# A change to a kernel

A Trainium2 kernel in Tile. Each change is traced through the code before it is run; then its result is given, and at the end why.

## The inputs

From the reference program:

~~~python
D_MODEL = 1024
BATCH = 1
SEQ = 512
DEPTH = 2
HG_HEADS = 4
HG_DK = 128
HG_DV = 128
HG_CHUNK = 64
HG_QK = HG_HEADS * HG_DK
HG_W = HG_HEADS * HG_DV
SG_GROUPS = 4
SG_CHUNK = 128
SG_W = 512
SG_GW = SG_W // SG_GROUPS
AT_QHEADS = 8
AT_KVHEADS = 2
AT_HD = 64
AT_WINDOW = 128
AT_BLOCK = 128
AT_W = AT_QHEADS * AT_HD
AT_KVW = AT_KVHEADS * AT_HD
ROPE_THETA = 10000.0
N_BRANCH = 3
EPS = 1e-6
N_IN = 3 * HG_QK + 2 * HG_W + 3 * SG_W + 2 * AT_W + 2 * AT_KVW + N_BRANCH * D_MODEL
kernel_name = 'hybrid_hgrn2_gmlp_swa_gated_block'
_drawn_inputs = setup_inputs
def setup_inputs(seed: int = 0) -> dict:
    key = jax.random.key(seed)
    ks = jax.random.split(key, 16)
    f32 = jnp.float32
    nrm = lambda k, shape, scale: jax.random.normal(k, shape, f32) * scale
    return {
        'x': jax.random.normal(ks[0], (BATCH, SEQ, D_MODEL), f32),
        'w_in': nrm(ks[1], (DEPTH, D_MODEL, N_IN), D_MODEL ** -0.5),
        'norm_gain': 1.0 + nrm(ks[2], (DEPTH, D_MODEL), 0.02),
        'lb_logits': nrm(ks[3], (DEPTH, 2 * HG_QK), 1.0),
        'hg_norm_gain': 1.0 + nrm(ks[4], (DEPTH, HG_HEADS, HG_DV), 0.02),
        'sg_ln_gain': 1.0 + nrm(ks[5], (DEPTH, SG_W), 0.02),
        'sg_ln_bias': nrm(ks[6], (DEPTH, SG_W), 0.02),
        'w_spatial': nrm(ks[7], (DEPTH, SG_GROUPS, SG_CHUNK, SG_CHUNK), SG_CHUNK ** -0.5),
        'b_spatial': 1.0 + nrm(ks[8], (DEPTH, SG_GROUPS, SG_CHUNK), 0.02),
        'q_norm_gain': 1.0 + nrm(ks[9], (DEPTH, AT_HD), 0.02),
        'k_norm_gain': 1.0 + nrm(ks[10], (DEPTH, AT_HD), 0.02),
        'sink_logits': nrm(ks[11], (DEPTH, AT_QHEADS), 0.5),
        'w_branch_a': nrm(ks[12], (DEPTH, HG_W, D_MODEL), HG_W ** -0.5),
        'w_branch_b': nrm(ks[13], (DEPTH, SG_W, D_MODEL), SG_W ** -0.5),
        'w_branch_c': nrm(ks[14], (DEPTH, AT_W, D_MODEL), AT_W ** -0.5),
        'w_out': nrm(ks[15], (DEPTH, D_MODEL, D_MODEL), D_MODEL ** -0.5),
    }
def setup_inputs(seed=0):
    import zlib
    import numpy as np
    out = dict(_drawn_inputs(seed))
    spreads = {}
    factors = {'hg_norm_gain': 6.476,
     'sg_ln_gain': 8.0,
     'sg_ln_bias': 8.0,
     'b_spatial': 8.0,
     'q_norm_gain': 8.0,
     'k_norm_gain': 8.0,
     'sink_logits': 8.0}
    for name, (base, spread) in spreads.items():
        noise = np.random.default_rng([zlib.crc32(name.encode()), seed]).standard_normal(out[name].shape)
        drawn = base * np.exp(spread * noise) if base else spread * noise
        out[name] = __import__('jax').numpy.asarray(drawn.astype(out[name].dtype))
    for name, factor in factors.items():
        out[name] = (out[name] * factor).astype(out[name].dtype)
    return out
~~~

## The kernel

This version passes the check below.

~~~python
import numpy as np
import concourse.bass as bass
from concourse import mybir
from concourse.masks import make_identity
F32 = mybir.dt.float32
F32R = mybir.dt.float32r
I32 = mybir.dt.int32
AF = mybir.ActivationFunctionType
ALU = mybir.AluOpType
AX = mybir.AxisListType.X
PSUM = bass.MemoryType.PSUM
P = 128
D = 1024
T = 512
L = 2
NT = T // P
KT = D // P
H = 4
EPS = 1e-6
NEG = -3.0e38
GC1 = 0.044715
GC2 = 2.0 * 0.7978845608028654
C_QA, C_FF, C_FB, C_IA, C_ZA = 0, 512, 1024, 1536, 2048
C_UB, C_VB, C_ZB = 2560, 3072, 3584
C_QC, C_KV, C_ZC = 4096, 4608, 4864
C_GA, C_GB, C_GC = 5376, 6400, 7424
R_LNG, R_LNB, R_BS, R_GQ, R_GQS, R_GK, R_GKS, R_SINK, R_LEN = 0, 512, 1024, 1536, 1600, 1664, 1728, 1792, 1800
V_LB, V_HG, V_LEN = 0, 16, 24
def weight_plan():
    plan = []
    def nat(c):
        plan.append(("n", c, 0))
        plan.append(("n", c, 1))
    for c in (C_QC, C_QC + 256):
        nat(c)
    for g in range(2):
        plan.append(("z", g))
    nat(C_KV)
    for g in range(2, 4):
        plan.append(("z", g))
    for c in (C_IA, C_IA + 256):
        nat(c)
    for h in range(H):
        for c in (C_QA, C_FF, C_FB, C_ZA):
            plan.append(("t", c + P * h))
    for br, cg in ((2, C_GC), (0, C_GA), (1, C_GB)):
        if br == 0:
            nat(C_VB)
            nat(C_VB + 256)
            for g in range(4):
                plan.append(("t", C_UB + P * g))
                plan.append(("t", C_ZB + P * g))
        for j in range(KT):
            plan.append(("t", cg + P * j))
            if j % 2 == 0:
                plan.append(("b", br, j))
    for u in range(4):
        plan.append(("o", u, 0))
        plan.append(("o", u, 1))
    return plan
PLAN = weight_plan()
NW = len(PLAN)
def pack_weights(w_in, wa, wb, wc, wo):
    out = np.empty((L * NW, P, 1024), w_in.dtype)
    for l in range(L):
        wi = w_in[l].reshape(KT, P, -1)
        wcp = wc[l].reshape(2, 4, 64, D).transpose(1, 0, 2, 3)
        br = [w.reshape(4, P, D) for w in (wa[l], wb[l], wcp)]
        w2 = wo[l].reshape(KT, P, D)
        for i, it in enumerate(PLAN):
            if it[0] == "t":
                blk = wi[:, :, it[1] : it[1] + P]
            elif it[0] == "z":
                g = C_ZC + it[1] * 64
                blk = np.concatenate([wi[:, :, g : g + 64], wi[:, :, g + 256 : g + 320]], axis=2)
            elif it[0] == "n":
                blk = wi[4 * it[2] : 4 * it[2] + 4, :, it[1] : it[1] + 256]
            elif it[0] == "b":
                w = br[it[1]]
                j = it[2]
                blk = np.concatenate([w[:, :, j * P : (j + 1) * P], w[:, :, (j + 1) * P : (j + 2) * P]], axis=0)
            else:
                blk = w2[4 * it[2] : 4 * it[2] + 4, :, it[1] * 256 : it[1] * 256 + 256]
            out[l * NW + i] = blk.transpose(1, 0, 2).reshape(P, 1024)
    return out
def custom(tile, off, dims):
    a = tile[:]
    return bass.AP(a.tensor, a.offset + off, [list(a.ap[0])] + [list(d) for d in dims])
def hybrid_kernel(tc, x, wpk, brow, gainb, pvec, wsp, trig, amask, imask, out):
    nc = tc.nc
    from contextlib import ExitStack
    with ExitStack() as es:
        cp = es.enter_context(tc.tile_pool(name="const", bufs=1))
        wp = es.enter_context(tc.tile_pool(name="wts", bufs=4))
        sb = es.enter_context(tc.tile_pool(name="work", bufs=2))
        pp = es.enter_context(tc.tile_pool(name="psum", bufs=3, space=PSUM))
        dp = es.enter_context(tc.tile_pool(name="spill", bufs=1, space=bass.MemoryType.DRAM))
        build(nc, tc, cp, wp, sb, pp, dp, x, wpk, brow, gainb, pvec, wsp, trig, amask, imask, out)
N_RAW, N_HI, N_LO = 4, 4, 4
N_M4, N_T2, N_PM, N_PS = 19, 8, 3, 5
def build(nc, tc, cp, wp, sb, pp, dp, x, wpk, brow, gainb, pvec, wsp, trig, amask, imask, out):
    V, S, G, E = nc.vector, nc.scalar, nc.gpsimd, nc.tensor
    cnt = [0]
    def nm(s):
        cnt[0] += 1
        return f"{s}_{cnt[0]}"
    def m4(shape=(P, 1024), dt=F32):
        return sb.tile(list(shape), dt, name=nm("m4"), tag="m4", bufs=N_M4)
    def t2(shape=(P, 512), dt=F32):
        return sb.tile(list(shape), dt, name=nm("t2"), tag="t2", bufs=N_T2)
    def small(n):
        return sb.tile([P, n], F32, name=nm("sm"), tag="small", bufs=24)
    def ps_main(shape=(P, 512)):
        return pp.tile(list(shape), F32, name=nm("pm"), tag="pm", bufs=N_PM)
    def ps_side(shape=(P, 512), dt=F32):
        return pp.tile(list(shape), dt, name=nm("ps"), tag="ps", bufs=N_PS)
    wstate = {"loaded": 0, "conv": 0}
    raws, his, los = {}, {}, {}
    def w_load_to(i):
        while wstate["loaded"] < min(i, L * NW):
            k = wstate["loaded"]
            t = wp.tile([P, 1024], F32, name=nm("wr"), tag="wr", bufs=N_RAW)
            pin(nc.sync.dma_start(t, wpk[k]))
            raws[k] = t
            wstate["loaded"] += 1
    def w_conv_to(i, order=None):
        while wstate["conv"] < min(i, L * NW):
            k = wstate["conv"]
            w_load_to(k + 1)
            r = raws.pop(k)
            hi = wp.tile([P, 1024], F32R, name=nm("wh"), tag="wh", bufs=N_HI)
            lo = wp.tile([P, 1024], F32R, name=nm("wl"), tag="wl", bufs=N_LO)
            split(r, hi, lo, order)
            his[k], los[k] = hi, lo
            wstate["conv"] += 1
    def split(src, hi_dst, lo_dst, order=None):
        a = S.copy(hi_dst, src)
        b = V.tensor_tensor(lo_dst, src, hi_dst.bitcast(F32), ALU.subtract)
        if order is not None:
            order(a)
            order(b)
    pin = tc.keep_in_program_order
    wi = [0]
    def w_next():
        i = wi[0]
        wi[0] += 1
        w_conv_to(i + 1)
        return his[i], los[i]
    def w_ahead(n):
        w_conv_to(wi[0] + n)
        w_load_to(wi[0] + n + N_RAW)
    def x_tile(src, tb):
        t = m4()
        pin(nc.sync.dma_start(t, src[tb * P : (tb + 1) * P, :]))
        return t
    def load_gain(l):
        t = m4()
        pin(nc.sync.dma_start(t, gainb[l].partition_broadcast(P)))
        return t
    xt = [x_tile(x, 0)]
    w_load_to(1)
    gain = load_gain(0)
    w_load_to(2)
    xt += [x_tile(x, tb) for tb in range(1, NT)]
    x1 = dp.tile([T, D], F32, name="x1")
    touch = small(1)
    V.memset(touch, 0.0)
    S.activation(touch, touch, AF.Sigmoid)
    ident = cp.tile([P, P], F32, name="ident")
    make_identity(nc, ident)
    identr = cp.tile([P, P], F32R, name="identr")
    V.tensor_copy(identr, ident)
    warm = ps_side()
    for _ in range(32):
        E.matmul(warm[:, :P], ident, ident, start=True, stop=True)
    def rstd(ss, n, scale, eng):
        v, y, a = small(n), small(n), small(n)
        eng.tensor_scalar(v, ss, scale, EPS, ALU.mult, ALU.add)
        eng.tensor_scalar(y.bitcast(I32), v.bitcast(I32), -0.5, float(0x5F3759DF), ALU.mult, ALU.add)
        eng.tensor_scalar_mul(v, v, -0.5)
        for _ in range(3):
            eng.tensor_tensor(a, y, y, ALU.mult)
            eng.tensor_tensor(a, a, v, ALU.mult)
            eng.scalar_tensor_tensor(y, a, 1.5, y, ALU.add, ALU.mult)
        return y
    def rope_row(l):
        rr = cp.tile([P, R_LEN - R_GQ], F32, name=nm("rr"), tag="rr", bufs=1)
        pin(nc.sync.dma_start(rr, brow[l, R_GQ:].partition_broadcast(P)))
        return rr
    def rope_tables(rr):
        tabs = cp.tile([P, 4, NT, 64], F32, name=nm("tabs"), tag="tabs", bufs=1)
        for i, sc in enumerate((0.125, 0.125, 1.0, 1.0)):
            gb = rr[:, 64 * i : 64 * i + 64].unsqueeze(1).broadcast_to((P, NT, 64))
            pin(V.scalar_tensor_tensor(tabs[:, i], trg[:, i % 2], sc, gb, ALU.mult, ALU.mult))
        return tabs
    def gate_consts(l, eng):
        br = cp.tile([P, R_GQ], F32, name=nm("br"), tag="br", bufs=1)
        eng.dma_start(br, brow[l, :R_GQ].partition_broadcast(P))
        ws = cp.tile([P, 4, P], F32, name=nm("ws"), tag="ws", bufs=1)
        eng.dma_start(ws, wsp[l])
        return br, ws
    class Prelude:
        def __init__(self, gain):
            self.gain = gain
            self.xs = {}
            self.r = {}
            self.hth = sb.tile([P, KT, T], F32R, name=nm("hth"), tag="hth", bufs=1)
            self.htl = sb.tile([P, KT, T], F32R, name=nm("htl"), tag="htl", bufs=1)
        def stats(self, tbs, eng, order=None):
            n = len(tbs)
            ss = small(n)
            for i, tb in enumerate(tbs):
                self.xs[tb] = m4()
                a = S.activation(self.xs[tb], xt[tb], AF.Square, accum_out=ss[:, i : i + 1])
                if order is not None:
                    order(a)
            r = rstd(ss, n, 1.0 / D, eng)
            for i, tb in enumerate(tbs):
                self.r[tb] = r[:, i : i + 1]
        def scale(self, tbs):
            for tb in tbs:
                V.scalar_tensor_tensor(self.xs[tb], xt[tb], self.r[tb], self.gain, ALU.mult, ALU.mult)
        def turn(self, tb, order=None):
            for half in range(2):
                pt = ps_side((P, 4, P))
                for k in range(4):
                    kk = half * 4 + k
                    E.transpose(pt[:, k, :], self.xs[tb][:, kk * P : (kk + 1) * P], ident)
                ks, ts = slice(4 * half, 4 * half + 4), slice(tb * P, (tb + 1) * P)
                split(pt, self.hth[:, ks, ts], self.htl[:, ks, ts], order)
    pre = Prelude(gain)
    pre.stats([0], V, pin)
    w_conv_to(1, pin)
    pre.scale([0])
    w_conv_to(2, pin)
    pre.stats([1], V, pin)
    pre.turn(0, pin)
    pre.scale([1])
    w_conv_to(3, pin)
    pre.turn(1, pin)
    w_conv_to(4, pin)
    pre.stats([2, 3], V, pin)
    trg = cp.tile([P, 2, NT, 64], F32, name="trg")
    pin(nc.sync.dma_start(trg, trig))
    rr = rope_row(0)
    w_load_to(N_RAW)
    am = cp.tile([P, 3 * P], F32, name="am")
    nc.sync.dma_start(am, amask)
    im = cp.tile([P, 5, 32], I32, name="im")
    nc.sync.dma_start(im, imask)
    pvc = cp.tile([P, V_LEN], F32, name="pvc")
    nc.sync.dma_start(pvc, pvec)
    lb = cp.tile([P, L, 8], F32, name="lb")
    oml = cp.tile([P, L, 8], F32, name="oml")
    def lower_bounds():
        lg = pvc[:, V_LB : V_LB + 16].rearrange("p (l c) -> p l c", l=L)
        mx = small(8)
        V.tensor_tensor(mx, lg[:, 0, :], lg[:, 1, :], ALU.max)
        ex = cp.tile([P, L, 8], F32, name="ex")
        for l in range(L):
            V.tensor_tensor(ex[:, l, :], lg[:, l, :], mx, ALU.subtract)
        S.activation(ex, ex, AF.Exp)
        den = small(8)
        V.tensor_tensor(den, ex[:, 0, :], ex[:, 1, :], ALU.add)
        rden = small(8)
        V.reciprocal(rden, den)
        for l in range(L):
            V.tensor_tensor(ex[:, l, :], ex[:, l, :], rden, ALU.mult)
        V.tensor_tensor(lb[:, 0, :], ex[:, 0, :], ex[:, 0, :], ALU.subtract)
        cs = small(8)
        V.tensor_tensor(cs, ex[:, 0, :], ex[:, 1, :], ALU.add)
        V.tensor_tensor(lb[:, 1, :], cs, ex[:, 0, :], ALU.subtract)
        V.tensor_scalar_max(lb, lb, 0.0)
        V.tensor_scalar(oml, lb, -1.0, 1.0, ALU.mult, ALU.add)
    def nat_pair(units, hth, htl, pair, mid=None):
        po = ps_main((P, 2, 256))
        for k in range(2):
            if k == 1 and mid is not None:
                mid()
            tb = 2 * pair + k
            n = 0
            for kt in range(8):
                wh, wl = units[kt // 4]
                o = (kt % 4) * 256
                lh = hth(kt, tb)
                ll = htl(kt, tb)
                for a, b in ((lh, wh), (ll, wh), (lh, wl)):
                    E.matmul(po[:, k, :], a, b[:, o : o + 256], start=n == 0, stop=n == 23)
                    n += 1
        return po
    def t_block(wh, wl, o, mvh, mvl, nk, mid=None):
        po = ps_main()
        n = 0
        for kt in range(nk):
            if kt == nk // 2 and mid is not None:
                mid()
            a = wh[:, o + kt * P : o + (kt + 1) * P]
            b = wl[:, o + kt * P : o + (kt + 1) * P]
            for s, m in ((a, mvh(kt)), (a, mvl(kt)), (b, mvh(kt))):
                E.matmul(po, s, m, start=n == 0, stop=n == 3 * nk - 1)
                n += 1
        return po
    sides = []
    credit = [0.0]
    turn = [0]
    WIDTH = 2
    def step(waiting):
        act = [g for g in sides[:WIDTH] if g not in waiting]
        if not act:
            return None
        turn[0] += 1
        g = act[turn[0] % len(act)]
        try:
            c = next(g)
        except StopIteration:
            sides.remove(g)
            return 0.0
        if c is None:
            waiting.append(g)
            return 0.0
        return c
    def advance(us):
        credit[0] += us
        waiting = []
        while sides and credit[0] > 0:
            c = step(waiting)
            if c is None:
                break
            credit[0] -= c
        credit[0] = min(credit[0], 2.0 * us if sides else 0.0)
    def flush(upto=()):
        while sides and (not upto or any(u in sides for u in upto)):
            step([])
        credit[0] = min(credit[0], 0.0)
    for l in range(L):
        hth, htl = pre.hth, pre.htl
        hg = pvc[:, V_HG + 4 * l : V_HG + 4 * l + 4]
        def hnat(t):
            return lambda kt, tb: t[:, kt, tb * P : (tb + 1) * P]
        def htok(t):
            return lambda kt: t[:, kt, :]
        hN = (hnat(hth), hnat(htl))
        hT = (htok(hth), htok(htl))
        def yget(ts):
            return lambda kt: ts[kt // 2][:, kt % 2, :]
        def ytiles():
            return [m4((P, 2, T), F32R) for _ in range(2)], [m4((P, 2, T), F32R) for _ in range(2)]
        def between(us, extra):
            if extra is not None:
                extra()
            advance(us)
        def nat_units(handlers, us, mids=()):
            n = len(handlers)
            u = []
            for pair in range(2):
                for i in range(n):
                    if pair == 0:
                        u.append((w_next(), w_next()))
                    extra = mids[i] if pair == 0 and i < len(mids) else None
                    po = nat_pair(u[i], *hN, pair, lambda: between(us, extra))
                    if pair == 1:
                        w_ahead(i + 1)
                    handlers[i](pair, po)
                    advance(us)
        def main_t():
            po = t_block(*w_next(), 0, *hT, KT, lambda: advance(2.6))
            w_ahead(1)
            return po
        qt = [None] * NT
        ktt = []
        vC = t2((P, NT, P))
        def norm_rope(src, nh, it, pair):
            w = 2 * nh * 64
            s4 = src.rearrange("p b (h d) -> p b h d", d=64)
            sq, a, b = t2(), t2(), t2()
            S.activation(sq[:, :w].rearrange("p (b n) -> p b n", b=2), src, AF.Square)
            a4 = a[:, :w].rearrange("p (b h d) -> p b h d", b=2, d=64)
            b4 = b[:, :w].rearrange("p (b h d) -> p b h d", b=2, d=64)
            tC = tabs[0][:, it, 2 * pair : 2 * pair + 2, :].unsqueeze(2).broadcast_to((P, 2, nh, 64))
            tS = tabs[0][:, it + 1, 2 * pair : 2 * pair + 2, :].unsqueeze(2).broadcast_to((P, 2, nh, 64))
            V.tensor_tensor(a4, s4, tC, ALU.mult)
            V.tensor_tensor(b4[:, :, :, 0:32], s4[:, :, :, 32:64], tS[:, :, :, 0:32], ALU.mult)
            V.tensor_tensor(b4[:, :, :, 32:64], s4[:, :, :, 0:32], tS[:, :, :, 32:64], ALU.mult)
            ss = small(2 * nh)
            V.tensor_reduce(ss, sq[:, :w].rearrange("p (h d) -> p h d", d=64), AX, ALU.add)
            V.tensor_tensor(a[:, :w], a[:, :w], b[:, :w], ALU.add)
            r = rstd(ss, 2 * nh, 1.0 / 64, V)
            return a[:, :w].rearrange("p (h d) -> p h d", d=64), r.unsqueeze(2).broadcast_to((P, 2 * nh, 64))
        def rope_q(u, pair, po):
            q8, r = norm_rope(po, 4, 0, pair)
            yield 3.0
            yield None
            V.tensor_tensor(q8, q8, r, ALU.mult)
            qn = m4((P, 8, P), F32R)
            split(q8, qn[:, :, 0:64], qn[:, :, 64:128])
            yield None
            yield None
            yield None
            yield None
            yield None
            yield None
            for k in range(2):
                tb = 2 * pair + k
                if qt[tb] is None:
                    qt[tb] = m4((P, 8, P), F32R)
                pt = ps_side((P, 4, P), F32R)
                for i in range(4):
                    E.transpose(pt[:, i, :], qn[:, 4 * k + i, :], identr)
                S.copy(qt[tb][:, 4 * u : 4 * u + 4, :], pt.bitcast(F32))
            yield 0.5
        def rope_k(pair, po):
            S.copy(vC[:, 2 * pair : 2 * pair + 2, :], po[:, :, 128:256])
            k4, r = norm_rope(po[:, :, 0:128], 2, 2, pair)
            yield 1.5
            yield None
            V.tensor_tensor(k4, k4, r, ALU.mult)
            k8 = k4.unsqueeze(2).broadcast_to((P, 4, 2, 64))
            kn = m4((P, 2, 4, 2, 64), F32R)
            split(k8, kn[:, 0], kn[:, 1])
            yield None
            yield None
            if not ktt:
                ktt.extend((m4((P, 2, T), F32R), m4((P, 2, T), F32R)))
            for hl in range(2):
                pt = ps_side((P, 4, P), F32R)
                for i in range(4):
                    E.transpose(pt[:, i, :], kn[:, hl, i].rearrange("p a d -> p (a d)"), identr)
                dst = ktt[hl][:, :, 2 * pair * P : 2 * (pair + 1) * P].rearrange("p h (b t) -> p b h t", b=2)
                S.copy(dst, pt.bitcast(F32).rearrange("p (b h) t -> p b h t", b=2))
            yield 0.5
        def begin(g):
            next(g)
            sides.append(g)
        def do_q(u):
            return lambda pair, po: begin(rope_q(u, pair, po))
        def do_kv(pair, po):
            begin(rope_k(pair, po))
        def attention(qb):
            k0, k1 = max(qb - 1, 0), min(qb + 2, NT)
            nkb = k1 - k0
            nk = nkb * P
            off = (k0 - qb + 1) * P
            rc, dn, mxs, m, esk = small(8), small(8), small(8), small(8), small(8)
            sms = []
            for h in range(8):
                g = h // 4
                if h % 2 == 0:
                    sm2 = m4((P, 2, nk))
                sms.append(sm2[:, h % 2, :])
                sp = ps_side()
                E.matmul(sp[:, :nk], qt[qb][:, h, :], ktt[0][:, g, k0 * P : k1 * P], start=True, stop=False)
                E.matmul(sp[:, :nk], qt[qb][:, h, :], ktt[1][:, g, k0 * P : k1 * P], start=False, stop=True)
                V.tensor_tensor_reduce(
                    sms[h], sp[:, :nk], am[:, off : off + nk], 1.0, NEG, ALU.add, ALU.max, mxs[:, h : h + 1]
                )
                yield 0.5
                if h == 3:
                    yield None
            V.tensor_tensor(m, mxs, sink, ALU.max)
            V.tensor_tensor(esk, sink, m, ALU.subtract)
            V.tensor_scalar_mul(m, m, -1.0)
            for h in range(8):
                S.activation(sms[h], sms[h], AF.Exp, bias=m[:, h : h + 1], accum_out=dn[:, h : h + 1])
            S.activation(esk, esk, AF.Exp)
            V.tensor_tensor(dn, dn, esk, ALU.add)
            V.reciprocal(rc, dn)
            yield 0.5
            yield None
            for h in range(8):
                V.tensor_scalar_mul(sms[h], sms[h], rc[:, h : h + 1])
            yield 2.0
            yield None
            po = ps_side((P, 4, P))
            pes = {}
            for kb in range(nkb + 1):
                if kb < nkb:
                    for g in range(2):
                        pt = ps_side((P, 4, P))
                        for i in range(4):
                            E.transpose(pt[:, i, :], sms[4 * g + i][:, kb * P : (kb + 1) * P], ident)
                        pes[kb, g] = t2((P, 4, P))
                        S.copy(pes[kb, g], pt)
                if kb > 0:
                    for g in range(2):
                        E.matmul(
                            po[64 * g : 64 * g + 64],
                            vC[:, k0 + kb - 1, 64 * g : 64 * g + 64],
                            pes[kb - 1, g],
                            start=kb == 1,
                            stop=kb == nkb,
                            tile_position=(0, 64 * g),
                        )
                yield 0.0
                yield None
            o = t2((P, 4, P))
            qs = slice(qb * P, (qb + 1) * P)
            for i in range(2):
                V.tensor_tensor(o[:, 2 * i : 2 * i + 2], po[:, 2 * i : 2 * i + 2], szc[i][:, :, qs], ALU.mult)
                split(o[:, 2 * i : 2 * i + 2], yCh[i][:, :, qs], yCl[i][:, :, qs])
            yield 1.5
        def rest_of_prelude():
            for tb in (2, 3):
                pre.turn(tb)
        def second_half():
            pre.scale([2, 3])
            tabs.append(rope_tables(rr))
        tabs = []
        sink = rr[:, R_SINK - R_GQ : R_SINK - R_GQ + 8]
        nat_units([do_q(0), do_q(1)], 2.6, (second_half, rest_of_prelude))
        szc = [m4((P, 2, T)) for _ in range(2)]
        for g in range(4):
            if g == 2:
                nat_units([do_kv], 2.6)
                if l == 0:
                    lower_bounds()
            po = main_t()
            sg = t2()
            S.activation(sg, po, AF.Sigmoid)
            V.tensor_tensor(szc[g // 2][:, g % 2, :], po, sg, ALU.mult)
            advance(2.6)
        flush()
        yCh, yCl = ytiles()
        att = [attention(qb) for qb in range(NT)]
        sides.extend(att)
        vA = [m4((P, 2, 512)) for _ in range(2)]
        def do_ia(u):
            def f(pair, po):
                S.copy(vA[pair][:, :, u * 256 : (u + 1) * 256], po)
            return f
        nat_units([do_ia(0), do_ia(1)], 2.6)
        yAh, yAl = ytiles()
        br, ws = gate_consts(l, nc.sync)
        def gates(po, d, h, ff, kd):
            sf, sk = t2(), t2()
            S.activation(sf, po, AF.Sigmoid)
            S.activation(sk, po, AF.Sigmoid, scale=-1.0)
            c = 4 * d + h
            o, b = oml[:, l, c : c + 1], lb[:, l, c : c + 1]
            V.tensor_scalar(ff[:, 1 - d, :], sf, o, b, ALU.mult, ALU.add)
            V.tensor_scalar_mul(kd[:, d, :], sk, o)
        def gla(h, q, ff, kd, sz):
            ksum = t2()
            V.tensor_tensor(ksum, kd[:, 0, :], kd[:, 1, :], ALU.add)
            qd = m4((P, 2, T))
            V.tensor_tensor(qd, ff, q.unsqueeze(1).broadcast_to((P, 2, T)), ALU.mult)
            cb = ps_side((P, 4, 4, 32))
            pc = sb.tile([P, 4, 32], F32, name=nm("pc"), tag="pc", bufs=2)
            pm = m4((P, 4, 256))
            def q_op(t0, m):
                if m < 32:
                    return custom(qd, t0, ([2 * m, 16 // m], [T + m, 2], [1, m]))
                return qd[:, (t0 // m) & 1, t0 : t0 + min(m, P)]
            def k_mix(m):
                kx = t2()
                S.copy(
                    kx.rearrange("p (g b m) -> p g b m", b=2, m=m), custom(kd, 0, ([2 * m, nb // 2], [T + m, 2], [1, m]))
                )
                return kx
            def k_op(t0, m):
                return kd[:, (t0 // m) & 1, t0 : t0 + min(m, P)]
            def compact(slot, kk, qq):
                for j in range(16):
                    p0 = 32 * (j % 4)
                    E.matmul(
                        cb[p0 : p0 + 32, slot, j // 4, :], kk(32 * j), qq(32 * j),
                        start=True, stop=True, tile_position=(0, p0),
                    )
            def diag_dst(off, n):
                return custom(pm, off, ([512, 2], [384, 2], [1, n]))
            m, lvl, nb = 1, 0, T
            kx = k_mix(m)
            yield 1.5
            yield None
            compact(0, lambda t: ksum[:, t : t + 32], lambda t: q[:, t : t + 32])
            V.tensor_copy(pc, cb[:, 0])
            while m < 256:
                if m <= 8:
                    slot = (lvl + 1) % 4
                    compact(slot, lambda t: kx[:, t : t + 32], lambda t: q_op(t, m))
                    V.copy_predicated(pc, im[:, lvl, :].unsqueeze(1).broadcast_to((P, 4, 32)), cb[:, slot])
                elif m <= 32:
                    if m == 16:
                        dg = ps_side((P, 4, P))
                    for j in range(16):
                        jq = j if m == 16 else j ^ 1
                        p0, f0 = 32 * (j % 4), 32 * (jq % 4)
                        E.matmul(
                            dg[p0 : p0 + 32, j // 4, f0 : f0 + 32],
                            kx[:, 32 * j : 32 * j + 32] if m == 16 else k_op(32 * j, m),
                            q_op(32 * jq, m),
                            start=True, stop=True, tile_position=(0, p0),
                        )
                elif m == 64:
                    for j in range(8):
                        p0, f0 = 64 * (j % 2), 64 * ((j ^ 1) % 2)
                        E.matmul(
                            dg[p0 : p0 + 64, j // 2, f0 : f0 + 64], k_op(64 * j, m), q_op(64 * (j ^ 1), m),
                            start=True, stop=True, tile_position=(0, p0),
                        )
                    S.copy(diag_dst(0, P), dg.rearrange("p (a b) t -> p a b t", a=2))
                    for qu in range(4):
                        pr = slice(32 * qu, 32 * qu + 32)
                        V.copy_predicated(
                            diag_dst(32 * qu, 32)[pr],
                            im[pr, 4, :].unsqueeze(1).unsqueeze(1).broadcast_to((32, 2, 2, 32)),
                            pc[pr].rearrange("p (a b) t -> p a b t", a=2),
                        )
                else:
                    l128 = ps_side((P, 4, P))
                    for c in range(4):
                        E.matmul(l128[:, c, :], k_op(P * c, m), q_op(P * (c ^ 1), m), start=True, stop=True)
                    S.copy(
                        custom(pm, 128, ([512, 2], [128, 2], [1, P])), l128.rearrange("p (a b) t -> p a b t", a=2)
                    )
                ng = nb // 2
                fv = ff.rearrange("p s (g b) -> p s g b", b=2)
                for side in range(2):
                    for t, d in ((qd, side), (kd, 1 - side)):
                        v = t[:, side, :].rearrange("p (g b m) -> p g b m", b=2, m=m)[:, :, side, :]
                        f = fv[:, d, :, 1 - side]
                        V.tensor_tensor(v, v, f.unsqueeze(2).broadcast_to((P, ng, m)), ALU.mult)
                if m < 128:
                    ffn = sb.tile([P, 2, ng], F32, name=nm("f2"), tag="f2", bufs=2)
                    V.tensor_tensor(ffn, fv[:, :, :, 0], fv[:, :, :, 1], ALU.mult)
                    ff = ffn
                m *= 2
                nb //= 2
                lvl += 1
                if m <= 16:
                    kx = k_mix(m)
                yield 1.8
                yield None
            kt = ps_side((P, 4, P))
            for c in range(4):
                E.transpose(kt[:, c, :], k_op(P * c, m), ident)
            kts = t2((P, 4, P))
            S.copy(kts, kt)
            yield None
            st = ps_side((P, 2, P))
            for hf in range(2):
                for c in range(2):
                    E.matmul(
                        st[:, hf, :], kts[:, 2 * hf + c, :], vA[hf][:, c, h * P : (h + 1) * P], start=c == 0, stop=c == 1
                    )
            sts = t2((P, 2, P))
            S.copy(sts, st)
            yield None
            po = ps_side((P, 4, P))
            for t in range(4):
                hf = t // 2
                for c in range(2):
                    E.matmul(
                        po[:, t, :],
                        pm[:, 2 * hf + c, (t % 2) * P : (t % 2 + 1) * P],
                        vA[hf][:, c, h * P : (h + 1) * P],
                        start=c == 0,
                        stop=False,
                    )
                E.matmul(po[:, t, :], q_op(P * t, m), sts[:, 1 - hf, :], start=False, stop=True)
            y = t2((P, 4, P))
            S.activation(y, po, AF.Square)
            ss = small(4)
            V.tensor_reduce(ss, y, AX, ALU.add)
            r = rstd(ss, 4, 1.0 / P, V)
            yield 0.7
            yield None
            yield None
            V.tensor_tensor(y, po, r.unsqueeze(2).broadcast_to((P, 4, P)), ALU.mult)
            yield 0.7
            yield None
            pt = ps_side()
            for t in range(4):
                E.transpose(pt[:, t * P : (t + 1) * P], y[:, t, :], ident)
            yf = t2()
            V.tensor_tensor(yf, pt, sz, ALU.mult)
            split(yf, yAh[h // 2][:, h % 2, :], yAl[h // 2][:, h % 2, :])
            yield 1.5
        glas = []
        for h in range(H):
            po = main_t()
            q = sb.tile([P, T], F32, name=nm("q"), tag="q", bufs=2)
            S.copy(q, po)
            advance(2.6)
            ff, kd = m4((P, 2, T)), m4((P, 2, T))
            for d in range(2):
                po = main_t()
                gates(po, d, h, ff, kd)
                advance(2.6)
            po = main_t()
            sz = sb.tile([P, T], F32, name=nm("sz"), tag="sz", bufs=2)
            S.activation(sz, po, AF.Sigmoid)
            V.scalar_tensor_tensor(sz, po, hg[:, h : h + 1], sz, ALU.mult, ALU.mult)
            g = gla(h, q, ff, kd, sz)
            glas.append(g)
            sides.append(g)
            advance(2.6)
        acc = []
        def merge(yh, yl, fn):
            pend = None
            for j in range(KT):
                po = main_t()
                sg = t2()
                S.activation(sg, po, AF.Sigmoid)
                if j % 2 == 0:
                    pend = w_next()
                advance(2.6)
                po = t_block(*pend, (j % 2) * 512, yget(yh), yget(yl), 4)
                w_ahead(1)
                fn(j, po, sg)
                advance(2.6)
        def acc_c(j, po, sg):
            if j % 2 == 0:
                acc.append(m4((P, 2, T)))
            V.tensor_tensor(acc[j // 2][:, j % 2, :], po, sg, ALU.mult)
        def acc_a(j, po, sg):
            V.tensor_tensor(sg, po, sg, ALU.mult)
            a = acc[j // 2][:, j % 2, :]
            V.tensor_tensor(a, a, sg, ALU.add)
        flush(att)
        merge(yCh, yCl, acc_c)
        vg = [m4((P, 2, 512)) for _ in range(2)]
        uz = []
        yBh, yBl = ytiles()
        def gelu(po, dst, tmp):
            S.activation(tmp, po, AF.Square)
            V.tensor_scalar(tmp, tmp, GC1, 1.0, ALU.mult, ALU.add)
            V.tensor_tensor(tmp, po, tmp, ALU.mult)
            S.activation(tmp, tmp, AF.Sigmoid, scale=GC2)
            V.tensor_tensor(dst, po, tmp, ALU.mult)
        def do_vb(u):
            def f(pair, po):
                tmp = t2((P, 2, 256))
                gelu(po, vg[pair][:, :, u * 256 : (u + 1) * 256], tmp)
            return f
        nat_units([do_vb(0), do_vb(1)], 2.6)
        def ln_v():
            mv = small(8)
            mv2 = mv.rearrange("p (n c) -> p n c", c=2)
            for n in range(NT):
                st = small(6)
                V.bn_stats(st, vg[n // 2][:, n % 2, :])
                V.bn_aggr(mv2[:, n, :], st)
            r = rstd(mv2[:, :, 1], NT, 1.0, V)
            yield 2.5
            yield None
            for n in range(NT):
                v = vg[n // 2][:, n % 2, :]
                V.tensor_scalar(v, v, mv2[:, n, 0:1], r[:, n : n + 1], ALU.subtract, ALU.mult)
                V.tensor_tensor(v, v, br[:, R_LNG : R_LNG + 512], ALU.mult)
                V.tensor_tensor(v, v, br[:, R_LNB : R_LNB + 512], ALU.add)
                yield 1.5
        def spatial(g):
            po = ps_side((P, 4, P))
            for n in range(NT):
                E.matmul(po[:, n, :], vg[n // 2][:, n % 2, g * P : (g + 1) * P], ws[:, g, :], start=True, stop=True)
            y = t2((P, 4, P))
            bs = br[:, R_BS + g * P : R_BS + (g + 1) * P].unsqueeze(1).broadcast_to((P, 4, P))
            V.tensor_tensor(y, po, bs, ALU.add)
            yf = y.rearrange("p n t -> p (n t)")
            u = uz[g // 2][:, g % 2, :]
            V.tensor_tensor(yf, yf, u, ALU.mult)
            split(yf, yBh[g // 2][:, g % 2, :], yBl[g // 2][:, g % 2, :])
            yield 2.0
        lnv = ln_v()
        sides.append(lnv)
        spat = []
        for g in range(4):
            if g % 2 == 0:
                uz.append(m4((P, 2, T)))
            po = main_t()
            u = uz[g // 2][:, g % 2, :]
            tmp = t2()
            gelu(po, u, tmp)
            advance(2.6)
            po = main_t()
            tmp = t2()
            S.activation(tmp, po, AF.Sigmoid)
            V.tensor_tensor(tmp, po, tmp, ALU.mult)
            V.tensor_tensor(u, u, tmp, ALU.mult)
            advance(2.6)
        flush([lnv] + glas)
        for g in range(4):
            sides.append(spatial(g))
        merge(yAh, yAl, acc_a)
        flush()
        mgh, mgl = [], []
        def acc_b(j, po, sg):
            if j % 2 == 0:
                mgh.append(m4((P, 2, T), F32R))
                mgl.append(m4((P, 2, T), F32R))
            V.tensor_tensor(sg, po, sg, ALU.mult)
            a = acc[j // 2][:, j % 2, :]
            V.tensor_tensor(a, a, sg, ALU.add)
            split(a, mgh[j // 2][:, j % 2, :], mgl[j // 2][:, j % 2, :])
        merge(yBh, yBl, acc_b)
        def mnat(ts):
            return lambda kt, tb: ts[kt // 2][:, kt % 2, tb * P : (tb + 1) * P]
        xt = [x_tile(x if l == 0 else x1, tb) for tb in range(NT)]
        more = l + 1 < L
        if more:
            rr = rope_row(l + 1)
            pre = Prelude(load_gain(l + 1))
        mN = (mnat(mgh), mnat(mgl))
        def out_pair(un, u, pair, mid=None):
            po = nat_pair(un, *mN, pair, mid)
            for k in range(2):
                tb = 2 * pair + k
                xv = xt[tb][:, u * 256 : (u + 1) * 256]
                V.tensor_tensor(xv, xv, po[:, k, :], ALU.add)
                if not more:
                    S.dma_start(out[tb * P : (tb + 1) * P, u * 256 : (u + 1) * 256], xv)
                elif u == 3:
                    S.dma_start(x1[tb * P : (tb + 1) * P, :], xt[tb])
            if more and u == 3:
                pre.stats([2 * pair, 2 * pair + 1], V)
        for u in range(2):
            un = (w_next(), w_next())
            out_pair(un, u, 0)
            out_pair(un, u, 1)
            w_ahead(2)
        un = [(w_next(), w_next()) for _ in range(2)]
        out_pair(un[0], 2, 0)
        out_pair(un[1], 3, 0)
        out_pair(un[0], 2, 1, (lambda: pre.scale([0, 1])) if more else None)
        w_ahead(1)
        def first_turns():
            pre.turn(0)
            pre.turn(1)
        out_pair(un[1], 3, 1, first_turns if more else None)
        w_ahead(2)
def host_arrays(inputs):
    a = {k: np.asarray(v) for k, v in inputs.items()}
    ct = np.ascontiguousarray
    f = a["x"].dtype
    arrays = {}
    arrays["x"] = ct(a["x"].reshape(T, D))
    arrays["wpk"] = pack_weights(a["w_in"], a["w_branch_a"], a["w_branch_b"], a["w_branch_c"], a["w_out"])
    def swap(g):
        return np.concatenate([g[:, 32:], g[:, :32]], axis=1)
    qg, kg = a["q_norm_gain"], a["k_norm_gain"]
    arrays["brow"] = ct(
        np.concatenate(
            [
                a["sg_ln_gain"],
                a["sg_ln_bias"],
                a["b_spatial"].reshape(L, 512),
                qg,
                swap(qg),
                kg,
                swap(kg),
                a["sink_logits"],
            ],
            axis=1,
        )
    )
    arrays["gainb"] = ct(a["norm_gain"])
    lbl = a["lb_logits"].reshape(L, 8, P).transpose(2, 0, 1).reshape(P, 16)
    hgt = a["hg_norm_gain"].transpose(2, 0, 1).reshape(P, 8)
    arrays["pvec"] = ct(np.concatenate([lbl, hgt], axis=1))
    arrays["wsp"] = ct(a["w_spatial"].transpose(0, 3, 1, 2))
    half = 32
    inv = (10000.0 ** (-np.arange(half, dtype=np.float64) / half)).astype(np.float32)
    ang = np.arange(T, dtype=np.float32)[:, None] * inv[None, :]
    c = np.cos(ang.astype(np.float64)).astype(np.float32)
    s = np.sin(ang.astype(np.float64)).astype(np.float32)
    cc = np.concatenate([c, c], axis=1).reshape(NT, P, 64).transpose(1, 0, 2)
    sn = np.concatenate([-s, s], axis=1).reshape(NT, P, 64).transpose(1, 0, 2)
    arrays["trig"] = ct(np.stack([cc, sn], axis=1))
    qi, ki = np.arange(P)[:, None], np.arange(P)[None, :]
    arrays["amask"] = ct(
        np.concatenate(
            [np.where(ki >= qi, 0.0, NEG), np.zeros((P, P)), np.where(ki <= qi, 0.0, NEG)], axis=1
        ).astype(np.float32)
    )
    si, ti = (np.arange(P) % 32)[:, None], np.arange(32)[None, :]
    xr = si ^ ti
    masks = [(xr >= m) & (xr < 2 * m) for m in (1, 2, 4, 8)] + [xr < 16]
    arrays["imask"] = ct(np.stack(masks, axis=1).astype(np.int32))
    assert arrays["x"].dtype == f
    return arrays
NAMES = ["x", "wpk", "brow", "gainb", "pvec", "wsp", "trig", "amask", "imask"]
def kernel(**inputs):
    import concourse.bacc as bacc
    import concourse.tile as tile
    from concourse.bass_utils import run_bass_kernel_spmd
    arrays = host_arrays(inputs)
    nc = bacc.Bacc("TRN2", target_bir_lowering=False, num_devices=1)
    args = [
        nc.dram_tensor(f"in_{n}", arrays[n].shape, mybir.dt.from_np(arrays[n].dtype), kind="ExternalInput").ap()
        for n in NAMES
    ]
    out = nc.dram_tensor("out_0_dram", (T, D), F32, kind="ExternalOutput").ap()
    with tile.TileContext(nc) as tc:
        hybrid_kernel(tc, *args, out)
    r = run_bass_kernel_spmd(nc, [{f"in_{n}": arrays[n] for n in NAMES}], core_ids=[0])
    return r.results[0]["out_0_dram"].reshape(1, T, D)
~~~

## The check

Each version is built for the chip and then run in the instruction-level simulator with its race detector on. The run must end, and the outputs must be finite and agree with the reference within bounds. A version can fail by a data race, a semaphore race, a deadlock, NaN or inf, wrong values, a read of memory that it has not written, or a refusal by the build. The simulator fills memory that was never written with NaN and refuses most reads of bytes that still belong to an earlier tile. Tile gives a tile its slot at its first write; tiles of one tag take their slots in the order in which the code first writes them, while other ready work may be reordered; a deadlock over slots is found when the kernel is built.

## Change 1, to the kernel above

~~~diff
--- before.py
+++ after.py
@@ -173,25 +173,25 @@
     warm = ps_side()
     for _ in range(32):
         E.matmul(warm[:, :P], ident, ident, start=True, stop=True)
-    def rstd(ss, n, scale, eng):
+    def rstd(ss, n, scale, eng, order=lambda ins: None):
         v, y, a = small(n), small(n), small(n)
-        eng.tensor_scalar(v, ss, scale, EPS, ALU.mult, ALU.add)
-        eng.tensor_scalar(y.bitcast(I32), v.bitcast(I32), -0.5, float(0x5F3759DF), ALU.mult, ALU.add)
-        eng.tensor_scalar_mul(v, v, -0.5)
+        order(eng.tensor_scalar(v, ss, scale, EPS, ALU.mult, ALU.add))
+        order(eng.tensor_scalar(y.bitcast(I32), v.bitcast(I32), -0.5, float(0x5F3759DF), ALU.mult, ALU.add))
+        order(eng.tensor_scalar_mul(v, v, -0.5))
         for _ in range(3):
-            eng.tensor_tensor(a, y, y, ALU.mult)
-            eng.tensor_tensor(a, a, v, ALU.mult)
-            eng.scalar_tensor_tensor(y, a, 1.5, y, ALU.add, ALU.mult)
+            order(eng.tensor_tensor(a, y, y, ALU.mult))
+            order(eng.tensor_tensor(a, a, v, ALU.mult))
+            order(eng.scalar_tensor_tensor(y, a, 1.5, y, ALU.add, ALU.mult))
         return y
     def rope_row(l):
         rr = cp.tile([P, R_LEN - R_GQ], F32, name=nm("rr"), tag="rr", bufs=1)
         pin(nc.sync.dma_start(rr, brow[l, R_GQ:].partition_broadcast(P)))
         return rr
-    def rope_tables(rr):
+    def rope_tables(rr, order=lambda ins: None):
         tabs = cp.tile([P, 4, NT, 64], F32, name=nm("tabs"), tag="tabs", bufs=1)
         for i, sc in enumerate((0.125, 0.125, 1.0, 1.0)):
             gb = rr[:, 64 * i : 64 * i + 64].unsqueeze(1).broadcast_to((P, NT, 64))
-            pin(V.scalar_tensor_tensor(tabs[:, i], trg[:, i % 2], sc, gb, ALU.mult, ALU.mult))
+            order(V.scalar_tensor_tensor(tabs[:, i], trg[:, i % 2], sc, gb, ALU.mult, ALU.mult))
         return tabs
     def gate_consts(l, eng):
         br = cp.tile([P, R_GQ], F32, name=nm("br"), tag="br", bufs=1)
@@ -206,7 +206,7 @@
             self.r = {}
             self.hth = sb.tile([P, KT, T], F32R, name=nm("hth"), tag="hth", bufs=1)
             self.htl = sb.tile([P, KT, T], F32R, name=nm("htl"), tag="htl", bufs=1)
-        def stats(self, tbs, eng, order=None):
+        def stats(self, tbs, eng, order=None, order2=lambda ins: None):
             n = len(tbs)
             ss = small(n)
             for i, tb in enumerate(tbs):
@@ -214,12 +214,12 @@
                 a = S.activation(self.xs[tb], xt[tb], AF.Square, accum_out=ss[:, i : i + 1])
                 if order is not None:
                     order(a)
-            r = rstd(ss, n, 1.0 / D, eng)
+            r = rstd(ss, n, 1.0 / D, eng, order2)
             for i, tb in enumerate(tbs):
                 self.r[tb] = r[:, i : i + 1]
-        def scale(self, tbs):
+        def scale(self, tbs, order=lambda ins: None):
             for tb in tbs:
-                V.scalar_tensor_tensor(self.xs[tb], xt[tb], self.r[tb], self.gain, ALU.mult, ALU.mult)
+                order(V.scalar_tensor_tensor(self.xs[tb], xt[tb], self.r[tb], self.gain, ALU.mult, ALU.mult))
         def turn(self, tb, order=None):
             for half in range(2):
                 pt = ps_side((P, 4, P))
@@ -332,7 +332,9 @@
         while sides and (not upto or any(u in sides for u in upto)):
             step([])
         credit[0] = min(credit[0], 0.0)
+    tabs = []
     for l in range(L):
+        more = l + 1 < L
         hth, htl = pre.hth, pre.htl
         hg = pvc[:, V_HG + 4 * l : V_HG + 4 * l + 4]
         def hnat(t):
@@ -470,6 +472,7 @@
                 V.tensor_scalar_mul(sms[h], sms[h], rc[:, h : h + 1])
             yield 2.0
             yield None
+            yield None
             po = ps_side((P, 4, P))
             pes = {}
             for kb in range(nkb + 1):
@@ -500,11 +503,11 @@
             yield 1.5
         def rest_of_prelude():
             for tb in (2, 3):
-                pre.turn(tb)
+                pre.turn(tb, pin)
         def second_half():
-            pre.scale([2, 3])
-            tabs.append(rope_tables(rr))
-        tabs = []
+            pre.scale([2, 3], pin)
+            if not tabs:
+                tabs.append(rope_tables(rr, pin))
         sink = rr[:, R_SINK - R_GQ : R_SINK - R_GQ + 8]
         nat_units([do_q(0), do_q(1)], 2.6, (second_half, rest_of_prelude))
         szc = [m4((P, 2, T)) for _ in range(2)]
@@ -763,6 +766,9 @@
             yield 2.0
         lnv = ln_v()
         sides.append(lnv)
+        if more:
+            rr = rope_row(l + 1)
+            tabs[0] = rope_tables(rr)
         spat = []
         for g in range(4):
             if g % 2 == 0:
@@ -796,9 +802,7 @@
         def mnat(ts):
             return lambda kt, tb: ts[kt // 2][:, kt % 2, tb * P : (tb + 1) * P]
         xt = [x_tile(x if l == 0 else x1, tb) for tb in range(NT)]
-        more = l + 1 < L
         if more:
-            rr = rope_row(l + 1)
             pre = Prelude(load_gain(l + 1))
         mN = (mnat(mgh), mnat(mgl))
         def out_pair(un, u, pair, mid=None):
@@ -806,13 +810,13 @@
             for k in range(2):
                 tb = 2 * pair + k
                 xv = xt[tb][:, u * 256 : (u + 1) * 256]
-                V.tensor_tensor(xv, xv, po[:, k, :], ALU.add)
+                pin(V.tensor_tensor(xv, xv, po[:, k, :], ALU.add))
                 if not more:
                     S.dma_start(out[tb * P : (tb + 1) * P, u * 256 : (u + 1) * 256], xv)
                 elif u == 3:
                     S.dma_start(x1[tb * P : (tb + 1) * P, :], xt[tb])
             if more and u == 3:
-                pre.stats([2 * pair, 2 * pair + 1], V)
+                pre.stats([2 * pair, 2 * pair + 1], V, None, pin)
         for u in range(2):
             un = (w_next(), w_next())
             out_pair(un, u, 0)
@@ -821,7 +825,7 @@
         un = [(w_next(), w_next()) for _ in range(2)]
         out_pair(un[0], 2, 0)
         out_pair(un[1], 3, 0)
-        out_pair(un[0], 2, 1, (lambda: pre.scale([0, 1])) if more else None)
+        out_pair(un[0], 2, 1, (lambda: pre.scale([0, 1], pin)) if more else None)
         w_ahead(1)
         def first_turns():
             pre.turn(0)
~~~

### Trace

1. The hunks in order.
- `rstd`, `rope_tables`, `scale`: gain an `order` argument, default no-op; `stats` gains `order2`, default no-op; `rope_tables` loses its fixed `pin`.
- `tabs = []` moves outside the layer loop; `more` moves to the loop head.
- `attention`: one more `yield None` before `po = ps_side((P, 4, P))`; tags `ps` (5 slots), `t2` (8), `m4` (19).
- `rest_of_prelude`, `second_half`: turns and scales pinned; tables built only `if not tabs`.
- After `sides.append(lnv)`: `rr = rope_row(l + 1)`, `tabs[0] = rope_tables(rr)`; tags `rr`, `tabs`, one slot each.
- The old `rope_row(l + 1)` before the output projection goes.
- `out_pair`: residual add, `rstd` of the next prelude and `pre.scale([0, 1])` pinned.
No shape, pool size or operand type changes.

2. Does `tabs[0]` hold the right layer's tables? Layer 0: `tabs` is empty, `second_half` runs as `mids[0]` inside `nat_pair` for pair 0, i = 0, before `handlers[0]` calls `norm_rope`; it appends tables from `rope_row(0)`. Layer 1: `tabs` is non-empty, nothing is built, and `tabs[0]` was replaced in layer 0 by tables from `brow[1, R_GQ:]`. All four `tabs[:, i]`, i = 0..3, are written from `trg` (loaded once) and `rr[:, 64*i : 64*i+64]`, within 264 columns. `more` is True for l = 0 and False for l = 1, so `brow[2]` is never indexed.

3. Does any layer 0 reader see the new `tabs` or `rr`? `tabs[0]` is read only in `norm_rope`, run by `begin(g)` through `next(g)`, long before. `sink = rr[:, 256:264]` is bound at the head of each layer to that layer's `rr`; in layer 1 it takes the early-loaded `rr`. Its readers are in `attention`, and `flush(att)` precedes `merge(yCh, yCl, acc_c)`, which precedes the new lines. Every reader of the old `rr` and `tabs` tile is therefore traced before the new tile's first write, and the single slot can be released.

4. Can the earlier pinned DMA into `rr` block the sync queue in a cycle? It sits in the pinned order among the weight loads. It waits for the readers of layer 0's `rr`: table building, `V.tensor_tensor(m, mxs, sink, ALU.max)` and `V.tensor_tensor(esk, sink, m, ALU.subtract)`. These depend only on instructions traced earlier, none on a later weight load. The unpinned table writes wait on this DMA and on the rope multiplies, both earlier. No cycle forms.

5. The pins. Each pin ties an instruction to earlier traced ones, so an edge points backwards in the trace. A cycle needs a slot whose release is traced after the write that wants it. That makes slot counts in trace order the thing to test, and the extra `yield None` is what alters that order. The pinned `rstd` takes v, y, a from `small` (24 slots); live beside them are `ss` and the y of the other pair: far below 24.

6. PSUM tag `ps` under the shifted attention. `WIDTH = 2` limits active generators to two. An attention holds `po` from its first matmul (`kb == 1`) to the final `V.tensor_tensor(o..., po...)`; each `pt` and `sp` has its reader traced in the same step. Two attentions: 2 held, 3 free. Attention with `gla`: `gla` holds `cb` until the m = 8 step, then `dg` from m = 16 to m = 64; `cb`'s last read is in the m = 8 step, so one is held across yields, and later `po` across four yields. Two held at most, with 5 slots.

7. Tag `t2`, 8 slots. Held: `vC` until the last attention matmul. In an attention step, `pes[kb-1, 0..1]` are live while `pes[kb, 0..1]` are written: 4 within a step, 2 across yields. Two attentions: 1 + 2 + 4 = 7. Main-line `sf`, `sk` are consumed before `advance`, when attention holds 2 + 2 + 1 = 5, giving 7. Attention with `gla`: `vC` 1, `ksum` and `kx` 2, attention 4: 7. `merge` holds `sg` over `advance`, but `flush(att)` has ended attention by then. The bound holds for any interleaving.

8. Tag `m4`, 19 slots, the tightest. Timeline: within one `advance` a generator runs to its next `yield None` or until credit ends. An attention has 4 such yields before, now 5, plus nkb + 1 (3, 4, 4, 3), so each attention lasts about one advance longer, and a pair about 9 to 10 advances. `nat_units` for IA gives 8 advances, each head gives 4 + 4 = 8. So attentions 0 and 1 end around advance 9 to 12 (head 0), and 2 and 3 around 19 to 24 (head 1, whose advances are 17 to 24).

9. Counting live `m4` while attentions 2 and 3 run: `qt[2]`, `qt[3]` and `ktt` (4) until the score matmuls; `szc` 2; `yCh`, `yCl` 4, written by attention 0; `vA` 2; `sm2` 4 + 4; `ff`, `kd` of head 0, 2. That gives 4 + 2 + 4 + 2 + 8 + 2 = 22 if all coincide, above 19. Resolving: `qt[2]` dies with its last score; `sm2` tiles arrive one per two heads; the last `sm2` first write is a `tensor_tensor_reduce`, with `qt[3]` and `ktt` still live in trace order: 3 + 2 + 4 + 2 + 8 = 19, plus `ff`, `kd` if already written.

10. When are `ff`, `kd` written relative to that point? `gates` for head 0, d = 0, follows advance 11; q takes advances 9 and 10. Credit: each attention costs 8 × 0.5 + 0.5 + 2.0 + 1.5 = 8.0, a pair 16, against 2.6 per advance. Scores 0..3 take advances 1 to 2, scores 4..7 advances 2 to 4, exp about 5, scaling about 6. With the old code the kb steps take 7 to 9 or 10, then the end. Now an empty step is added, so attention 0 ends near 11 and attention 1 near 12. Attention 2 starts scores near 11 or 12, attention 3 near 12 or 13, with `ff`, `kd` of head 0 live.

11. Staggering decides. In the passing order attention 3's last `sm2` also came after advance 11 (start near 11, two or more advances of scores), so the passing code met the same count. The count of step 9 is then too high or relieved: the first write of attention 3's fourth `sm2` with attention 2's four live gives 19 + 2 = 21 by this tally, which the passing build accepted, so the real interleaving may differ, for instance through starts earlier than estimated. The estimate is not exact enough to close this. A one-advance delay moves the `sm2` writes toward the `ff`, `kd` writes, so the margin shrinks.

12. Weighing. Values, written-before-read and `ps`, `t2` counts close. The open item is `m4` pressure from the delayed attention; unpinned `gates` writes may be scheduled later than traced, which relieves it, since they hold no resource attention needs except `t2` slots. The riskiest new access, the early `rr` load, is closed by `flush(att)`. A slot deadlock at build is possible but not shown; a pass is forecast.

Verdict before the run: it passes the check (chance of passing: 66 in 100).

### Result

The version deadlocked.

~~~text
DeadlockException: Deadlock detected!
Tile br_1047_6853 (needed by I-6854, InstDMACopy from kernel.py::198) is waiting for a slot of tag 'br' of pool 'const' (bufs=1); all of that tag's slots are held by br_233_1409.
Tile ws_1048_6855 (needed by I-6856, InstDMACopy from kernel.py::200) is waiting for a slot of tag 'ws' of pool 'const' (bufs=1); all of that tag's slots are held by ws_234_1411.
Tile f2_377_2214 (needed by I-2215, InstTensorTensor from kernel.py::627) is waiting for a slot of tag 'f2' of pool 'work' (bufs=2); all of that tag's slots are held by f2_373_2137, f2_375_2190.
Tile pm_424_2571 (needed by I-2572, InstMatmult from kernel.py::300) is waiting for a slot of tag 'pm' of pool 'psum' (bufs=3); all of that tag's slots are held by pm_387_2282, pm_400_2386, pm_417_2507.
Tile sz_422_2557 (needed by I-2558, InstActivation from kernel.py::694) is waiting for a slot of tag 'sz' of pool 'work' (bufs=2); all of that tag's slots are held by sz_308_1754, sz_365_2104.
Tile wh_475_2941 (needed by I-2943, InstTensorCopy from kernel.py::137) is waiting for a slot of tag 'wh' of pool 'wts' (bufs=4); all of that tag's slots are held by wh_419_2551, wh_435_2621, wh_454_2762, wh_464_2850.
Tile wr_477_2945 (needed by I-2946, InstDMACopy from kernel.py::123) is waiting for a slot of tag 'wr' of pool 'wts' (bufs=4); all of that tag's slots are held by wr_421_2555, wr_437_2625, wr_456_2766, wr_466_2854.
If the tiles on a line above must be live at the same time, raise bufs= for their tag or give some of them another tag.
  line 897, in kernel: with tile.TileContext(nc) as tc:
~~~

## Trying a fix

f2_377 waits on tag f2 (2 slots), held by f2_373 and f2_375. The ids match `gla` of head 0 writing f2_373 at m = 16, head 1 writing f2_375 at m = 1 during head 2's q block, then head 0 reaching m = 32. There `V.tensor_tensor(ffn, fv[:, :, :, 0], fv[:, :, :, 1], ALU.mult)` reads f2_373 while writing f2_377, so 373 cannot go first; 375 waits for head 1's next step, whose f2 write comes after 377. The added `yield None` in `attention` likely delayed head 0 into this overlap. sz, pm, wh, wr, br and ws stall behind it. `WIDTH = 2` allows one held tile per generator plus one being written, so f2 needs three slots. Raising the count keeps the new interleaving and serves later head pairs in both layers too.

~~~diff
--- before.py
+++ after.py
@@ -624,5 +624,5 @@
                         V.tensor_tensor(v, v, f.unsqueeze(2).broadcast_to((P, ng, m)), ALU.mult)
                 if m < 128:
-                    ffn = sb.tile([P, 2, ng], F32, name=nm("f2"), tag="f2", bufs=2)
+                    ffn = sb.tile([P, 2, ng], F32, name=nm("f2"), tag="f2", bufs=3)
                     V.tensor_tensor(ffn, fv[:, :, :, 0], fv[:, :, :, 1], ALU.mult)
                     ff = ffn
~~~

Two active generators hold at most two f2 tiles across yields and a third during the product, so three slots suffice for any interleaving. The slot costs 2 KiB per partition; the tiles sum to 209088 bytes before and 211136 after, below about 212,800. What remains is a second fault behind this one: the shifted heads may strain sz, pm or m4. Head 0 should end before head 3's gates are traced, so a pass is likelier. Chance of passing: 82 in 100.

The patched version passed the check.

The run confirms that three `f2` slots end the deadlock and that no second fault shows in the check; the patched version was not run on a chip. The patch cures the fault: it adds no order, keeps the whole change and gives up 2 KiB per partition. The count rests on `WIDTH = 2`, and a wider setting would need more slots. That the added `yield None` set it off stays likely, as no run tested that line alone.

## Why change 1 failed

The deciding rule comes from the check's description: tiles of one tag are first written in code order. The slot that a later step of the other generator would free only with its own `f2` write is therefore no help to an earlier write.

The same `f2` lines stand in the passing kernel. Only timing protected them: with two slots it can build only if each head makes its last `f2` write, at m = 64, before the next head's first.

On a chip. The build stops while the instructions are being ordered, so no program exists and nothing reaches a chip.

The trace in hindsight. No step visited `f2`. Step 1 tied the new yield to "tags `ps` (5 slots), `t2` (8), `m4` (19)", and step 5's "slot counts in trace order" were tested only for those, `small`, `rr` and `tabs`. Steps 6 and 7 covered two attentions and "Attention with `gla`", never two `gla` together, although `sides[:WIDTH]` allows it.

Step 8 put the end of attentions 2 and 3 "around 19 to 24". Head 0's `gla` is queued at advance 16 and needs eight stretches between yields to pass m = 64, while head 1's joins at advance 24. Setting that against `tag="f2", bufs=2` and `ff = ffn` held across `yield None` would have shown the risk.

Step 8's "4 such yields before, now 5" is false; the count is 3, now 4. Step 6's "`po` across four yields" is also false; three yields lie between its writes and its last read. The `m4` suspicion of steps 9 to 12 was no fault: the message names no `m4` wait, and the patched version passes with `m4` unchanged. Step 12's relief is false, however: `ff` and `kd` are `m4` tiles, so their first writes in `gates` keep code order within the tag and cannot be put off behind later `sm2` writes.

To carry over. When a change adds or removes a yield among interleaved generators, list every tag whose tile lives across a yield in the generators queued behind, including the small `bufs=2` ones. Count slots for every set of generators that may be active together, two instances of the same one included: the tiles of the tag that each instance holds across its yields, plus those that the main line or a queued generator holds meanwhile, plus one for each new tile that a step first writes while those are still held.
